# A change to a kernel

A Trainium2 kernel in Tile. Each change is traced through the code before it is run; then its result is given, and at the end why.

## The inputs

From the reference program:

~~~python
D_MODEL = 1024
BATCH = 1
SEQ = 256
DEPTH = 1
N_HEADS_A = 8
HEAD_DIM = 64
WIDTH_A = N_HEADS_A * HEAD_DIM
IDX_HEADS = 8
IDX_DIM = 64
TOPK_MAX = 256
N_HEADS_B = 8
WIDTH_B = N_HEADS_B * HEAD_DIM
N_BUCKETS = 32
MAX_DISTANCE = 128
PEER_HEADS = 8
N_KEYS = 128
N_EXPERTS = N_KEYS * N_KEYS
PEER_QDIM = 256
PEER_HALF = PEER_QDIM // 2
PEER_TOPK = 16
Q_BLOCK = 128
TOK_CHUNK = 128
EPS = 1e-6
IN_SPLIT_SIZES = (WIDTH_A, WIDTH_A, WIDTH_A,
                  IDX_HEADS * IDX_DIM, IDX_DIM, IDX_HEADS,
                  WIDTH_B, WIDTH_B, WIDTH_B,
                  D_MODEL, D_MODEL)
IN_WIDTH = 3 * WIDTH_A + IDX_HEADS * IDX_DIM + IDX_DIM + IDX_HEADS + 3 * WIDTH_B + 2 * D_MODEL
kernel_name = "hybrid_dsa_stickbreak_peer_block"
_drawn_inputs = setup_inputs
def setup_inputs(seed: int = 0) -> dict:
    key = jax.random.key(seed)
    ks = jax.random.split(key, 20)
    D = D_MODEL
    nrm = jax.random.normal
    x = nrm(ks[0], (BATCH, SEQ, D), jnp.float32)
    c = nrm(ks[1], (BATCH, D), jnp.float32)
    w_ada = nrm(ks[2], (DEPTH, D, 6 * D), jnp.float32) * (0.5 * D ** -0.5)
    b_ada = nrm(ks[3], (DEPTH, 6 * D), jnp.float32) * 0.01
    norm1_g = 1.0 + 0.05 * nrm(ks[4], (DEPTH, D), jnp.float32)
    norm2_g = 1.0 + 0.05 * nrm(ks[5], (DEPTH, D), jnp.float32)
    w_in = nrm(ks[6], (DEPTH, D, IN_WIDTH), jnp.float32) * D ** -0.5
    rel_bias = nrm(ks[7], (N_BUCKETS, N_HEADS_A), jnp.float32) * 0.5
    w_proj_a = nrm(ks[8], (DEPTH, WIDTH_A, D), jnp.float32) * WIDTH_A ** -0.5
    w_proj_b = nrm(ks[9], (DEPTH, WIDTH_B, D), jnp.float32) * WIDTH_B ** -0.5
    w_out = nrm(ks[10], (DEPTH, D, D), jnp.float32) * D ** -0.5
    peer_wq = nrm(ks[11], (DEPTH, D, PEER_HEADS * PEER_QDIM), jnp.float32) * D ** -0.5
    peer_sub_keys = nrm(ks[12], (DEPTH, PEER_HEADS, 2, N_KEYS, PEER_HALF), jnp.float32) * PEER_HALF ** -0.5
    peer_u = nrm(ks[13], (DEPTH, N_EXPERTS, D), jnp.float32) * D ** -0.5
    peer_v = nrm(ks[14], (DEPTH, N_EXPERTS, D), jnp.float32) * PEER_HEADS ** -0.5
    final_g = 1.0 + 0.05 * nrm(ks[15], (D,), jnp.float32)
    return {"x": x, "c": c, "w_ada": w_ada, "b_ada": b_ada, "norm1_g": norm1_g, "norm2_g": norm2_g,
            "w_in": w_in, "rel_bias": rel_bias, "w_proj_a": w_proj_a, "w_proj_b": w_proj_b,
            "w_out": w_out, "peer_wq": peer_wq, "peer_sub_keys": peer_sub_keys, "peer_u": peer_u,
            "peer_v": peer_v, "final_g": final_g}
def setup_inputs(seed=0):
    import zlib
    import numpy as np
    out = dict(_drawn_inputs(seed))
    spreads = {}
    factors = {'b_ada': 5.488, 'norm1_g': 4.382, 'norm2_g': 4.082, 'rel_bias': 3.143}
    for name, (base, spread) in spreads.items():
        noise = np.random.default_rng([zlib.crc32(name.encode()), seed]).standard_normal(out[name].shape)
        drawn = base * np.exp(spread * noise) if base else spread * noise
        out[name] = __import__('jax').numpy.asarray(drawn.astype(out[name].dtype))
    for name, factor in factors.items():
        out[name] = (out[name] * factor).astype(out[name].dtype)
    return out
~~~

## The kernel

This version passes the check below.

~~~python
import math
from contextlib import ExitStack
import numpy as np
import concourse.bass as bass
import concourse.tile as tile
from concourse import mybir
F32 = mybir.dt.float32
F32R = mybir.dt.float32r
F16 = mybir.dt.float16
BF = mybir.dt.bfloat16
U32 = mybir.dt.uint32
AF = mybir.ActivationFunctionType
OP = mybir.AluOpType
AX = mybir.AxisListType
PSUM = bass.MemoryType.PSUM
DRAM = bass.MemoryType.DRAM
P = 128
T = 256
D = 1024
ND = 8
EPS = 1e-6
NEG = -3.0e38
GONE = -3.3e38
MASK = -1.0e30
GS = 16384.0
N_BUCKETS = 32
IDX_SCALE = (64 ** -0.5) * (8 ** -0.5)
RAW_AHEAD = 4
SPLIT_AHEAD = 2
STASH = 46
class Stream:
    def __init__(self, nc, pools, items):
        self.nc, self.items = nc, items
        self.raw, self.hi, self.lo = pools
        self.raws, self.parts = {}, {}
        self.il = self.isp = self.ic = 0
    def load(self):
        src = self.items[self.il][1]
        t = self.raw.tile([P, D], F32, tag="raw", name="raw")
        self.nc.sync.dma_start(t, src)
        self.raws[self.il] = t
        self.il += 1
    def split(self):
        nc, i = self.nc, self.isp
        while self.il < min(len(self.items), i + RAW_AHEAD):
            self.load()
        kind, _, arg = self.items[i]
        raw = self.raws.pop(i)
        if kind == "vec":
            arg(raw)
        else:
            h = self.hi.tile([P, D], F32R, tag="h", name="wh")
            nc.scalar.activation(h, raw, AF.Copy)
            l = self.lo.tile([P, D], F32R, tag="l", name="wl")
            arg.tensor_sub(l, raw, h.bitcast(F32))
            self.parts[i] = (h, l)
        self.isp += 1
    def next(self):
        while self.items[self.ic][0] == "vec":
            if self.isp <= self.ic:
                self.split()
            self.ic += 1
        i, ahead = self.ic, 0
        while self.isp < len(self.items):
            if self.isp > i and sum(1 for k in self.parts if k > i) >= SPLIT_AHEAD:
                break
            self.split()
        self.ic += 1
        return self.parts.pop(i)
def body(tc, A, out, dbg=None):
    nc = tc.nc
    top = ExitStack()
    enter = top.enter_context
    enter(tc.manual_schedule())
    pool = lambda name, bufs, stack=enter, **k: stack(tc.tile_pool(name=name, bufs=bufs, **k))
    def tap(name, t):
        if dbg is not None and name in dbg:
            nc.sync.dma_start(dbg[name], t)
    cst = pool("cst", 1)
    ring = (pool("raw", RAW_AHEAD + 1), pool("hi", SPLIT_AHEAD + 2), pool("lo", SPLIT_AHEAD + 2))
    keep = pool("keep", 1)
    scr = pool("scr", 1, space=DRAM)
    mod = cst.tile([P, 48], F32, name="mod")
    par = cst.tile([P, 64], F32, name="par")
    def vec(j, after=None):
        def f(raw):
            nc.vector.tensor_tensor_reduce(junk, raw, cond, 1.0, par[:, j:j + 1], OP.mult, OP.add,
                                           accum_out=mod[:, j:j + 1])
            if after:
                after()
        return ("vec", A["ada"][j], f)
    V = nc.vector
    items = []
    for dt in range(ND):
        items += [vec(dt), vec(8 + dt, (lambda d: lambda: make_hn(d))(dt))]
        items += [("mat", A["w1"][dt, h], V) for h in range(2)]
    late = [vec(j) for j in range(16, 48)]
    for nm, n in (("w2", 29), ("wpa", 4), ("wpb", 4), ("wout", 8), ("wq", 16)):
        for i in range(n):
            items.append(("mat", A[nm][i], V))
            if late and (nm != "w2" or i >= 4):
                items.append(late.pop(0))
    assert not late
    n1, n2 = min(STASH - 2, 56), 36
    order, nu, nv = [], 0, 0
    while nv < 128:
        if nu < n1 or (nv == 64 and nu < 64 + n2):
            order.append(("u", nu))
            nu += 1
        elif nu <= nv:
            order.append(("u", nu))
            nu += 1
        else:
            order.append(("v", nv))
            nv += 1
            if nv > 64 and nu < 128:
                order.append(("u", nu))
                nu += 1
    k = 0
    for kind, i in order:
        first = (kind == "u" and (i < n1 or 64 <= i < 64 + n2))
        eng = nc.gpsimd if first and i % 2 == 0 else V
        items.append(("mat", A[kind][i], eng))
    S = Stream(nc, ring, items)
    ident = cst.tile([P, P], F32, name="ident")
    ones = cst.tile([P, P], F32, name="ones")
    nc.vector.memset(ones, 1.0)
    nc.gpsimd.affine_select(ident, ones, pattern=[[-1, P]], base=0, channel_multiplier=1,
                            compare_op=OP.is_equal, fill=0.0)
    low = cst.tile([P, P], F32, name="low")
    nc.gpsimd.affine_select(low, ones, pattern=[[-1, P]], base=0, channel_multiplier=1,
                            compare_op=OP.is_gt, fill=0.0)
    identb = cst.tile([P, P], BF, name="identb")
    nc.vector.tensor_copy(identb, ident)
    zb = cst.tile([P, P], BF, name="zb")
    nc.vector.memset(zb, 0.0)
    dmask = cst.tile([P, P], BF, name="dmask")
    nc.gpsimd.affine_select(dmask, zb, pattern=[[1, P]], base=0, channel_multiplier=-1,
                            compare_op=OP.is_gt, fill=MASK)
    iota = cst.tile([P, P], F32, name="iota")
    nc.gpsimd.iota(iota, pattern=[[1, P]], base=0, channel_multiplier=0, allow_small_or_imprecise_dtypes=True)
    iota16 = cst.tile([P, P], F16, name="iota16")
    nc.vector.tensor_copy(iota16, iota)
    iotab = cst.tile([P, 16], BF, name="iotab")
    nc.vector.tensor_copy(iotab, iota[:, :16])
    hh = keep.tile([P, ND, T], F32R, name="hh")
    hl = keep.tile([P, ND, T], F32R, name="hl")
    x2s = ExitStack()
    x2 = pool("x2p", 1, x2s.enter_context).tile([P, ND, T], F32, name="x2")
    mixs = ExitStack()
    mix = pool("mix", 1, mixs.enter_context)
    mw = pool("mw", 2, mixs.enter_context)
    cond = mix.tile([P, D], F32, name="cond")
    junk = mix.tile([P, D], BF, name="junk")
    nc.sync.dma_start(x2, A["xT"])
    nc.sync.dma_start(cond, A["c"].to_broadcast([P, D]))
    nc.sync.dma_start(par, A["par"])
    def rstd_of(ps, pl):
        v = pl.tile([P, T], F32, name="rv")
        nc.vector.tensor_scalar(v, ps, 1.0 / D, EPS, op0=OP.mult, op1=OP.add)
        s = pl.tile([P, T], F32, name="rs")
        nc.scalar.activation(s, v, AF.Sqrt)
        r = pl.tile([P, T], F32, name="rr")
        nc.vector.reciprocal(r, s)
        nc.vector.tensor_mul(s, r, r)
        nc.vector.scalar_tensor_tensor(v, s, -0.5, v, op0=OP.mult, op1=OP.mult)
        nc.vector.scalar_tensor_tensor(r, v, 1.5, r, op0=OP.add, op1=OP.mult)
        return r
    def three(ps, wh, wl, xh, xl, start, stop, **k):
        nc.tensor.matmul(ps, wh, xh, start=start, stop=False, **k)
        nc.tensor.matmul(ps, wh, xl, start=False, stop=False, **k)
        nc.tensor.matmul(ps, wl, xh, start=False, stop=stop, **k)
    xr = mix.tile([P, ND, T], F32, tag="b8", name="xr")
    g1 = cst.tile([P, 16], F32, name="g1")
    relb = mix.tile([N_BUCKETS, 8], F32, name="relb")
    oneh = mix.tile([N_BUCKETS, 384], F32, name="oneh")
    bias = mix.tile([P, 8, T], F32, tag="d8", name="bias")
    rscr = scr.tile([8, P, 385], F32, name="rscr")
    def make_hn(dt):
        nc.vector.scalar_tensor_tensor(g1[:, dt:dt + 1], mod[:, 8 + dt:9 + dt], 1.0, par[:, 48 + dt:49 + dt],
                                       op0=OP.add, op1=OP.mult)
        hn = mw.tile([P, T], F32, name="hn")
        nc.vector.tensor_scalar(hn, xr[:, dt], g1[:, dt:dt + 1], mod[:, dt:dt + 1], op0=OP.mult, op1=OP.add)
        nc.scalar.activation(hh[:, dt], hn, AF.Copy)
        nc.vector.tensor_sub(hl[:, dt], hn, hh[:, dt].bitcast(F32))
    p0s = ExitStack()
    p0 = pool("p0", 1, p0s.enter_context, space=PSUM)
    sq = mix.tile([P, ND, T], F32, tag="a8", name="sq")
    nc.scalar.activation(sq[:, :4], x2[:, :4], AF.Square)
    nc.scalar.activation(sq[:, 4:], x2[:, 4:], AF.Square)
    ss = p0.tile([P, 512], F32, name="ss")
    for dt in range(ND):
        nc.tensor.matmul(ss[:, :T], ones, sq[:, dt], start=dt == 0, stop=dt == ND - 1)
    rstd = rstd_of(ss[:, :T], mix)
    for dt in range(ND):
        nc.vector.tensor_mul(xr[:, dt], x2[:, dt], rstd)
    sg = mix.tile([P, D], F32, tag="r4", name="sg")
    nc.scalar.activation(sg, cond, AF.Sigmoid)
    nc.vector.tensor_mul(cond, cond, sg)
    nc.sync.dma_start(relb, A["relb"])
    nc.sync.dma_start(oneh, A["oneh"])
    relx = mix.tile([N_BUCKETS, 8, P], F32, tag="q4", name="relx")
    nc.vector.tensor_copy(relx, relb[:, :, None].to_broadcast([N_BUCKETS, 8, P]))
    for h in range(8):
        rb = p0.tile([P, 512], F32, tag=f"rb{h % 2}", name="rb")
        nc.tensor.matmul(rb[:, :384], relx[:, h], oneh, start=True, stop=True)
        rbs = mw.tile([P, 384], F32, tag="ex", name="rbs")
        nc.scalar.activation(rbs, rb[:, :384], AF.Copy)
        nc.sync.dma_start(rscr[h, :, :384], rbs)
        r = rscr[h]
        nc.sync.dma_start(bias[:, h], bass.AP(tensor=r.tensor, offset=r.offset + 127, ap=[[384, P], [1, T]]))
    p0s.close()
    p1s = ExitStack()
    p1 = pool("p1", 8, p1s.enter_context, space=PSUM)
    acc = [p1.tile([P, 512], F32, tag="a", name=f"a{i}") for i in range(8)]
    for dt in range(ND):
        for half in range(2):
            wh, wl = S.next()
            for jj in range(8):
                j = half * 8 + jj
                three(acc[j // 2][:, (j % 2) * T:(j % 2 + 1) * T], wh[:, jj * P:(jj + 1) * P],
                      wl[:, jj * P:(jj + 1) * P], hh[:, dt], hl[:, dt], dt == 0 and j % 2 == 0, dt == ND - 1,
                      skip_group_check=True)
    qi = mix.tile([P, 4, T], F32, tag="q4", name="qi")
    qa = mix.tile([P, 4, T], F32, name="qa")
    ka = mix.tile([P, 4, T], F32, name="ka")
    qb = mix.tile([P, 4, T], F32, name="qb")
    kb = mix.tile([P, 4, T], F32, name="kb")
    ki2 = mix.tile([P, T], F32, name="ki2")
    wiT = mix.tile([P, T], F32, name="wiT")
    c3 = lambda t, a: t[:, a:a + 2].rearrange("p a b -> p (a b)")
    nc.scalar.activation(ki2[:64], acc[2][:64, :T], AF.Copy)
    nc.scalar.activation(wiT[64:], acc[2][64:, :T], AF.Copy)
    nc.sync.dma_start(ki2[64:], ki2[:64])
    nc.vector.tensor_copy(c3(qi, 0), acc[0])
    nc.vector.tensor_copy(c3(qi, 2), acc[1])
    nc.scalar.activation(qa[:, 0], acc[2][:, T:], AF.Copy, scale=0.125)
    nc.scalar.activation(c3(qa, 1), acc[3], AF.Copy, scale=0.125)
    nc.scalar.activation(qa[:, 3], acc[4][:, :T], AF.Copy, scale=0.125)
    nc.vector.tensor_copy(ka[:, 0], acc[4][:, T:])
    nc.vector.tensor_copy(c3(ka, 1), acc[5])
    nc.vector.tensor_copy(ka[:, 3], acc[6][:, :T])
    nc.scalar.activation(qb[:, 0], acc[6][:, T:], AF.Copy, scale=0.125)
    nc.scalar.activation(c3(qb, 1), acc[7], AF.Copy, scale=0.125)
    p1s.close()
    tap("qi", qi)
    tap("qa", qa)
    tap("ka", ka)
    psm = pool("psm", 2, space=PSUM)
    pats = ExitStack()
    pat = pool("pat", 6, pats.enter_context, space=PSUM)
    at = lambda: pat.tile([P, 512], F32, tag="at", name="at")
    va = mix.tile([P, 2, 512], F32, name="va")
    vb = mix.tile([P, 2, 512], F32, name="vb")
    gate = [mix.tile([P, 8, T], F32, tag="b8", name="gateA"), mix.tile([P, 8, T], F32, tag="c8", name="gateB")]
    yh = [mix.tile([P, 4, T], F32R, name="yh0"), None]
    yl = [mix.tile([P, 4, T], F32R, name="yl0"), None]
    madd = [mix.tile([P, T], BF, name=f"madd{i}") for i in range(2)]
    def attention():
        wi = mix.tile([P, 2, 8], F32, name="wi")
        w = at()
        for tt in range(2):
            nc.tensor.transpose(w[:, tt * 64:tt * 64 + 64], wiT[64:, tt * P:(tt + 1) * P], ident[64:, 64:])
        nc.vector.tensor_copy(wi, w[:, :P].rearrange("p (a b) -> p a b", a=2)[:, :, :8])
        yield
        rels = {}
        for tt in (1, 0):
            n = (tt + 1) * P
            rel = mix.tile([P, 8, n], F32, tag="a8" if tt else "r4", name=f"rel{tt}")
            rels[tt] = rel
            per = 512 // n
            for h0 in range(0, 8, 2 * per):
                for e in range(2):
                    s = at()
                    r = slice(64 * e, 64 * e + 64)
                    for k in range(per):
                        nc.tensor.matmul(s[:, k * n:(k + 1) * n], qi[r, h0 // 2 + k, tt * P:(tt + 1) * P], ki2[r, :n],
                                         start=True, stop=True)
                    nc.scalar.activation(rel[:, h0 + e:h0 + 2 * per:2], s.rearrange("p (a b) -> p a b", a=per),
                                         AF.Relu)
                yield
        for tt in (1, 0):
            n = (tt + 1) * P
            rel = rels[tt]
            sc = mw.tile([P, T], F32, name="isc")[:, :n]
            nc.vector.tensor_scalar(sc, rel[:, 0], wi[:, tt, 0:1], 0.0, op0=OP.mult, op1=OP.add)
            for h in range(1, 8):
                nc.vector.scalar_tensor_tensor(sc, rel[:, h], wi[:, tt, h:h + 1], sc, op0=OP.mult, op1=OP.add)
            nc.vector.tensor_scalar(sc, sc, IDX_SCALE, None, op0=OP.mult)
            sm = mw.tile([P, T], F32, name="ism")[:, :n]
            nc.gpsimd.affine_select(sm, sc, pattern=[[-1, n]], base=tt * P, channel_multiplier=1,
                                    compare_op=OP.is_ge, fill=NEG)
            yield
            m8 = mw.tile([P, 8], F32, name="m8")
            for k in range(8):
                nc.vector.max(m8, sm)
                nc.vector.match_replace(sm, m8, sm, GONE)
                if k in (2, 5):
                    yield
            mk = mw.tile([P, T], BF, name="mk")[:, :n]
            nc.vector.tensor_scalar(mk, sm, GONE, MASK, op0=OP.not_equal, op1=OP.mult)
            nc.gpsimd.affine_select(madd[tt][:, :n], mk, pattern=[[-1, n]], base=tt * P, channel_multiplier=1,
                                    compare_op=OP.is_ge, fill=MASK)
            yield
        tap("madd", madd[1])
        units = [(tt, q) for tt in (1, 0) for q in range(2)]
        L, Pm = {}, {}
        def a1(i):
            tt, q = units[i]
            n, off = (tt + 1) * P, (1 - tt) * P
            lt = [at(), at()]
            for r in range(2):
                rr = slice(64 * r, 64 * r + 64)
                for e in range(2):
                    hp = 2 * q + e
                    nc.tensor.matmul(lt[r][:, e * T:e * T + n], qa[rr, hp, tt * P:(tt + 1) * P], ka[rr, hp, :n],
                                     start=True, stop=False)
                    nc.tensor.matmul(lt[r][:, e * T:e * T + n], identb, madd[tt][:, :n], start=False, stop=True)
            lg = mw.tile([P, 4, T], F32, tag="b4a", name="lg")
            st = mw.tile([P, 16], F32, name="st")
            for k in range(4):
                e, r = divmod(k, 2)
                nc.vector.tensor_tensor_reduce(lg[:, k, :n], lt[r][:, e * T:e * T + n], bias[:, 4 * q + k, off:off + n],
                                               1.0, NEG, OP.add, OP.max, accum_out=st[:, k:k + 1])
            nc.vector.tensor_scalar(st[:, 4:8], st[:, 0:4], -1.0, None, op0=OP.mult)
            for k in range(4):
                nc.scalar.activation(lg[:, k, :n], lg[:, k, :n], AF.Exp, bias=st[:, 4 + k:5 + k],
                                     accum_out=st[:, 8 + k:9 + k])
            nc.vector.reciprocal(st[:, 12:16], st[:, 8:12])
            for k in range(4):
                nc.vector.tensor_scalar(lg[:, k, :n], lg[:, k, :n], st[:, 12 + k:13 + k], None, op0=OP.mult)
            Pm[i] = lg
        def a2(i):
            tt, q = units[i]
            p = Pm.pop(i)
            ns = tt + 1
            pt = mw.tile([P, 8, P], F32, tag="b4b", name="pt")
            for e in range(2):
                tp = at()
                for k in range(2 * ns):
                    nc.tensor.transpose(tp[:, k * P:(k + 1) * P], p[:, 2 * e + k // ns, (k % ns) * P:(k % ns + 1) * P],
                                        ident)
                nc.scalar.activation(pt[:, e * 2 * ns:(e + 1) * 2 * ns].rearrange("p a b -> p (a b)"),
                                     tp[:, :2 * ns * P], AF.Copy)
            L[i] = pt
        def a3(i):
            tt, q = units[i]
            pt = L.pop(i)
            ns = tt + 1
            o = at()
            for k in range(4):
                e, r = divmod(k, 2)
                h = 4 * q + k
                for s in range(ns):
                    nc.tensor.matmul(o[64 * r:64 * r + 64, e * P:(e + 1) * P], va[:, s, h * 64:h * 64 + 64],
                                     pt[:, k * ns + s], start=s == 0, stop=s == ns - 1)
            ts = slice(tt * P, (tt + 1) * P)
            d = yh[0][:, 2 * q:2 * q + 2, ts]
            o3 = o[:, :T].rearrange("p (a b) -> p a b", a=2)
            nc.scalar.activation(d, o3, AF.Copy)
            nc.vector.tensor_sub(yl[0][:, 2 * q:2 * q + 2, ts], o3, d.bitcast(F32))
        for i in range(len(units) + 2):
            if i < len(units):
                a1(i)
            if 0 <= i - 1 < len(units):
                a2(i - 1)
            if 0 <= i - 2 < len(units):
                a3(i - 2)
            yield
        Z, E = {}, {}
        yh[1] = mix.tile([P, 4, T], F32R, tag="q4", name="yh1")
        yl[1] = mix.tile([P, 4, T], F32R, tag="r4", name="yl1")
        def b1(hp):
            lb = mw.tile([P, 2, 384], F32, tag="b4a", name="lb")
            lm = mw.tile([P, 2, 384], F32, tag="b4b", name="lm")
            ex = mw.tile([P, 2, 384], F32, name="ex")
            zs = []
            for r in range(2):
                rr = slice(64 * r, 64 * r + 64)
                z = at()
                zs.append(z)
                nc.tensor.matmul(z[:, :T], kb[rr, hp, :P], qb[rr, hp], start=True, stop=False, skip_group_check=True)
                nc.tensor.matmul(z[:, :P], identb, dmask, start=False, stop=True, skip_group_check=True)
                nc.tensor.matmul(z[:, T:384], kb[rr, hp, P:], qb[rr, hp, P:], start=True, stop=False,
                                 skip_group_check=True)
                nc.tensor.matmul(z[:, T:384], identb, dmask, start=False, stop=True, skip_group_check=True)
                nc.scalar.activation(ex[:, r], z[:, :384], AF.Abs)
            nc.scalar.activation(ex, ex, AF.Exp, scale=-1.0)
            nc.scalar.activation(ex, ex, AF.Ln, bias=1.0)
            for r in range(2):
                nc.vector.scalar_tensor_tensor(lb[:, r], zs[r][:, :384], 0.0, ex[:, r], op0=OP.min, op1=OP.subtract)
                nc.vector.tensor_sub(lm[:, r], lb[:, r], zs[r][:, :384])
            Z[hp] = (lb, lm)
        def b2(hp):
            lb, lm = Z.pop(hp)
            for r in range(2):
                s = at()
                nc.tensor.matmul(s[:, :T], low, lm[:, r, :T], start=True, stop=False, skip_group_check=True)
                nc.tensor.matmul(s[:, P:T], ones, lm[:, r, T:], start=False, stop=True, skip_group_check=True)
                nc.tensor.matmul(s[:, T:384], low, lm[:, r, T:], start=True, stop=True, skip_group_check=True)
                nc.vector.tensor_add(lb[:, r], lb[:, r], s[:, :384])
            nc.scalar.activation(lb, lb, AF.Exp)
            E[hp] = lb
        def b3(hp):
            a = E.pop(hp)
            o = at()
            for r in range(2):
                h = 2 * hp + r
                rr = slice(64 * r, 64 * r + 64)
                nc.tensor.matmul(o[rr, :T], vb[:, 0, h * 64:h * 64 + 64], a[:, r, :T], start=True, stop=False,
                                 skip_group_check=True)
                nc.tensor.matmul(o[rr, P:T], vb[:, 1, h * 64:h * 64 + 64], a[:, r, T:], start=False, stop=True,
                                 skip_group_check=True)
            nc.scalar.activation(yh[1][:, hp], o[:, :T], AF.Copy)
            nc.vector.tensor_sub(yl[1][:, hp], o[:, :T], yh[1][:, hp].bitcast(F32))
        for i in range(6):
            if i < 4:
                b1(i)
            if 0 <= i - 1 < 4:
                b2(i - 1)
            if 0 <= i - 2 < 4:
                b3(i - 2)
            yield
    bg = attention()
    steps = [0]
    def advance(gen):
        try:
            next(gen)
            steps[0] += 1
            return True
        except StopIteration:
            return False
    def col_piece(wh, wl, nk, xh, xl, o, jj):
        for k in range(nk):
            c = (jj * nk + k) * P
            three(o, wh[:, c:c + P], wl[:, c:c + P], xh[:, k], xl[:, k], k == 0, k == nk - 1)
    def val_piece(q, o2):
        wh, wl = S.next()
        for e in range(2):
            dt = 2 * q + e
            for tt in range(2):
                th, tl = hh[:, dt, tt * P:(tt + 1) * P], hl[:, dt, tt * P:(tt + 1) * P]
                mh, ml = wh[:, e * 512:(e + 1) * 512], wl[:, e * 512:(e + 1) * 512]
                nc.tensor.matmul(o2[tt], th, mh, start=dt == 0, stop=False)
                nc.tensor.matmul(o2[tt], th, ml, start=False, stop=False)
                nc.tensor.matmul(o2[tt], tl, mh, start=False, stop=dt == ND - 1)
    mm = lambda: psm.tile([P, 512], F32, tag="mm", name="mm")
    def values(dst):
        o2 = [mm(), mm()]
        for q in range(4):
            val_piece(q, o2)
            if q < 3:
                advance(bg)
        for tt in range(2):
            nc.scalar.activation(dst[:, tt], o2[tt], AF.Copy)
        advance(bg)
    def proj(dst, scale=1.0):
        wh, wl = S.next()
        o = mm()
        col_piece(wh, wl, ND, hh, hl, o[:, :T], 0)
        nc.scalar.activation(dst, o[:, :T], AF.Copy, scale=scale)
        advance(bg)
    values(va)
    proj(qb[:, 3], 0.125)
    for i in range(4):
        proj(kb[:, i])
    values(vb)
    for i in range(16):
        proj(gate[i // 8][:, i % 8])
    nc.scalar.activation(gate[0], gate[0], AF.Sigmoid)
    nc.scalar.activation(gate[1], gate[1], AF.Sigmoid)
    m1 = mix.tile([P, ND, T], F32, tag="a8", name="m1")
    ml = mix.tile([P, ND, T], F32R, name="ml")
    for i in range(4):
        wh, wl = S.next()
        o = mm()
        for jj in range(2):
            col_piece(wh, wl, 4, yh[0], yl[0], o[:, jj * T:(jj + 1) * T], jj)
        nc.vector.tensor_mul(c3(m1, 2 * i), o, c3(gate[0], 2 * i))
        advance(bg)
    while advance(bg):
        pass
    tap("yA", yh[0].bitcast(F32))
    tap("yB", yh[1].bitcast(F32))
    mh = mix.tile([P, ND, T], F32R, tag="d8", name="mh")
    for i in range(4):
        wh, wl = S.next()
        o = mm()
        for jj in range(2):
            col_piece(wh, wl, 4, yh[1], yl[1], o[:, jj * T:(jj + 1) * T], jj)
        m = mw.tile([P, 512], F32, name="m")
        nc.vector.tensor_mul(m, o, c3(gate[1], 2 * i))
        nc.vector.tensor_add(m, m, c3(m1, 2 * i))
        nc.scalar.activation(c3(mh, 2 * i), m, AF.Copy)
        nc.vector.tensor_sub(c3(ml, 2 * i), m, c3(mh, 2 * i).bitcast(F32))
    nc.vector.scalar_tensor_tensor(g1[:, 8:], mod[:, 32:40], 1.0, par[:, 56:64], op0=OP.add, op1=OP.mult)
    ss = at()
    sq = mix.tile([P, ND, T], F32, tag="c8", name="sq2")
    xr = mix.tile([P, ND, T], F32, tag="b8", name="xr2")
    for i in range(ND + 1):
        if i < ND:
            wh, wl = S.next()
            o = mm()
            col_piece(wh, wl, ND, mh, ml, o[:, :T], 0)
            nc.vector.scalar_tensor_tensor(x2[:, i], o[:, :T], mod[:, 16 + i:17 + i], x2[:, i], op0=OP.mult,
                                           op1=OP.add)
            nc.scalar.activation(sq[:, i], x2[:, i], AF.Square)
        if i > 0:
            nc.tensor.matmul(ss[:, :T], ones, sq[:, i - 1], start=i == 1, stop=i == ND)
    tap("x2", x2)
    rstd = rstd_of(ss[:, :T], mix)
    xscr = scr.tile([2, P, D], F32, name="xscr")
    gscr = scr.tile([8, P], F32, name="gscr")
    tp = at()
    nc.tensor.transpose(tp[:8, :P], mod[:, 40:48], ident)
    gr = mix.tile([8, P], F32, tag="rv", name="gr")
    nc.vector.tensor_copy(gr, tp[:8, :P])
    nc.sync.dma_start(gscr, gr)
    for q in range(4):
        tt, d0 = divmod(q * 512, D)
        tp = at()
        for e in range(4):
            nc.tensor.transpose(tp[:, e * P:(e + 1) * P], x2[:, d0 // P + e, tt * P:(tt + 1) * P], ident)
        xt = mw.tile([P, 512], F32, tag="m", name="xt")
        nc.scalar.activation(xt, tp, AF.Copy)
        nc.sync.dma_start(xscr[tt, :, d0:d0 + 512], xt)
    for dt in range(ND):
        nc.vector.tensor_mul(xr[:, dt], x2[:, dt], rstd)
        hn = mw.tile([P, T], F32, name="hn")
        nc.scalar.activation(hn, xr[:, dt], AF.Identity, bias=mod[:, 24 + dt:25 + dt], scale=g1[:, 8 + dt:9 + dt])
        nc.scalar.activation(hh[:, dt], hn, AF.Copy)
        nc.vector.tensor_sub(hl[:, dt], hn, hh[:, dt].bitcast(F32))
    pats.close()
    mixs.close()
    x2s.close()
    gps = pool("gps", 2, space=PSUM)
    scs = ExitStack()
    sps = pool("sps", 4, scs.enter_context, space=PSUM)
    main = pool("main", 1)
    work = pool("work", 2)
    stash = pool("stash", STASH)
    oneb = pool("oneb", 3)
    G = []
    i1T = main.tile([P, T], F32, name="i1T")
    i2T = main.tile([P, T], F32, name="i2T")
    i2T2 = main.tile([P, T], F32, name="i2T2")
    gh = main.tile([P, T], F32, name="gh")
    gl = main.tile([P, T], F32, name="gl")
    tks = ExitStack()
    tk = pool("tk", 1, tks.enter_context)
    tw = pool("tw", 2, tks.enter_context)
    sk = [tk.tile([P, D], F32, name=f"sk{i}") for i in range(2)]
    for i in range(2):
        nc.sync.dma_start(sk[i], A["sk"][i])
    V1 = [tk.tile([P, 8, 16], F32, name=f"V1{i}") for i in range(2)]
    V2 = [tk.tile([P, 8, 16], F32, name=f"V2{i}") for i in range(2)]
    I1 = [tk.tile([P, 8, 16], U32, name=f"I1{i}") for i in range(2)]
    I2 = [tk.tile([P, 8, 16], U32, name=f"I2{i}") for i in range(2)]
    TV = [tk.tile([P, 8, 16], F32, name=f"TV{i}") for i in range(2)]
    TP = [tk.tile([P, 8, 16], U32, name=f"TP{i}") for i in range(2)]
    scores = {}
    def top16(src, n, v, ix):
        tmp = tw.tile([P, T], F32, name="tmp")[:, :n]
        nc.vector.max(v[:, 0:8], src)
        nc.vector.max_index(ix[:, 0:8], v[:, 0:8], src)
        nc.vector.match_replace(tmp, v[:, 0:8], src, GONE)
        nc.vector.max(v[:, 8:16], tmp)
        nc.vector.max_index(ix[:, 8:16], v[:, 8:16], tmp)
    def lookup(sel, vals, o):
        eq = tw.tile([P, 8, 16, 16], BF, name="eq")
        for h in range(8):
            nc.vector.tensor_tensor(eq[:, h], sel[:, h, :, None].to_broadcast([P, 16, 16]),
                                    iotab[:, None, :].to_broadcast([P, 16, 16]), op=OP.is_equal)
            nc.vector.tensor_tensor(eq[:, h], eq[:, h], vals[:, h, None, :].to_broadcast([P, 16, 16]), op=OP.mult)
        nc.vector.tensor_reduce(o, eq, op=OP.add, axis=AX.X)
    def topk():
        for h in range(8):
            while h not in scores:
                yield 0
            s = scores.pop(h)
            for tt in range(2):
                top16(s[:, tt * 2], P, V1[tt][:, h], I1[tt][:, h])
                yield 1100
                top16(s[:, tt * 2 + 1], P, V2[tt][:, h], I2[tt][:, h])
                yield 1100
                cand = tw.tile([P, 16, 16], F32, name="cand")
                nc.vector.tensor_tensor(cand, V1[tt][:, h, :, None].to_broadcast([P, 16, 16]),
                                        V2[tt][:, h, None, :].to_broadcast([P, 16, 16]), op=OP.add)
                top16(cand.rearrange("p a b -> p (a b)"), T, TV[tt][:, h], TP[tt][:, h])
                yield 2000
        for tt in range(2):
            e = tw.tile([P, 8, 16], F32, name="e")
            nc.vector.tensor_tensor(e, TV[tt], TV[tt][:, :, 0:1].to_broadcast([P, 8, 16]), op=OP.subtract)
            nc.scalar.activation(e, e, AF.Exp)
            sm = tw.tile([P, 8], F32, name="sm")
            ab = tw.tile([P, 8, 16], U32, name="ab")
            sel = [tw.tile([P, 8, 16], BF, name=f"sel{i}") for i in range(2)]
            lst = [tw.tile([P, 8, 16], BF, name=f"lst{i}") for i in range(2)]
            nc.vector.tensor_scalar(ab, TP[tt], 4, None, op0=OP.logical_shift_right)
            nc.vector.tensor_copy(sel[0], ab)
            nc.vector.tensor_scalar(ab, TP[tt], 15, None, op0=OP.bitwise_and)
            nc.vector.tensor_copy(sel[1], ab)
            nc.vector.tensor_copy(lst[0], I1[tt])
            nc.vector.tensor_copy(lst[1], I2[tt])
            yield 1300
            nc.vector.tensor_reduce(sm, e, op=OP.add, axis=AX.X)
            nc.vector.reciprocal(sm, sm)
            nc.vector.tensor_tensor(e, e, sm[:, :, None].to_broadcast([P, 8, 16]), op=OP.mult)
            ix = [tw.tile([P, 8, 16], F32, name=f"ix{i}") for i in range(2)]
            for c in range(2):
                lookup(sel[c], lst[c], ix[c])
                yield 7000
            tp = gps.tile([P, 512], F32, tag="g", name="tp")
            for k, src in enumerate((ix[0], ix[1], e)):
                nc.tensor.transpose(tp[:, k * P:(k + 1) * P], src.rearrange("p a b -> p (a b)"), ident)
            ts = slice(tt * P, (tt + 1) * P)
            nc.scalar.activation(i1T[:, ts], tp[:, :P], AF.Copy)
            nc.scalar.activation(i2T[:, ts], tp[:, P:2 * P], AF.Copy)
            nc.scalar.activation(gl[:, ts], tp[:, 2 * P:3 * P], AF.Copy, scale=GS)
            g16 = tw.tile([P, P], F16, name="g16")
            nc.vector.tensor_copy(g16, gl[:, ts])
            nc.vector.tensor_copy(gh[:, ts], g16)
            nc.vector.tensor_sub(gl[:, ts], gl[:, ts], gh[:, ts])
            yield 700
        nc.vector.tensor_scalar(i2T2, i2T, -64.0, None, op0=OP.add)
        tap("i1T", i1T)
        tap("i2T", i2T)
        tap("gh", gh)
    def build(half):
        if not half:
            tks.close()
            G.append(pool("G", 1).tile([P, 64, T], F32, name="G"))
        ix2 = i2T2 if half else i2T
        prev = None
        for t0 in range(0, T + 8, 8):
            cur = None
            if t0 < T:
                o = oneb.tile([P, 8, T], F16, name="o")
                for k in range(8):
                    t = t0 + k
                    nc.vector.tensor_scalar(o[:, k, :P], iota16, i1T[:, t:t + 1], None, op0=OP.is_equal)
                    nc.vector.tensor_scalar(o[:, k, P:P + 64], iota16[:, :64], ix2[:, t:t + 1], gh[:, t:t + 1],
                                            op0=OP.is_equal, op1=OP.mult)
                    nc.vector.tensor_scalar(o[:, k, P + 64:], iota16[:, :64], ix2[:, t:t + 1], gl[:, t:t + 1],
                                            op0=OP.is_equal, op1=OP.mult)
                cur = (o, t0)
            if prev:
                o, tb = prev
                gp = gps.tile([P, 512], F32, tag="g", name="gp")
                for k in range(8):
                    d = gp[:, k * 64:(k + 1) * 64]
                    nc.tensor.matmul(d, o[:, k, :P], o[:, k, P:P + 64], start=True, stop=False)
                    nc.tensor.matmul(d, o[:, k, :P], o[:, k, P + 64:], start=False, stop=True)
                nc.scalar.activation(G[0][:, :, tb:tb + 8].rearrange("p i k -> p k i"),
                                     gp.rearrange("p (k i) -> p k i", k=8), AF.Copy, scale=1.0 / GS)
            prev = cur
            yield 2300
    def chain(*gens):
        for g in gens:
            yield from g
    state = {"left": 0.0}
    def run(gen, budget):
        state["left"] += budget
        while state["left"] > 0:
            try:
                c = next(gen)
            except StopIteration:
                state["left"] = 0.0
                return False
            if c == 0:
                state["left"] = 0.0
                return True
            state["left"] -= c
        return True
    bg = chain(topk(), build(0))
    qs = {}
    def score(h):
        sp = sps.tile([P, 512], F32, tag="s", name="sp")
        for tt in range(2):
            for c in range(2):
                nc.tensor.matmul(sp[:, (tt * 2 + c) * P:(tt * 2 + c + 1) * P], qs[c][:, tt * P:(tt + 1) * P],
                                 sk[h // 4][:, ((h % 4) * 2 + c) * P:((h % 4) * 2 + c + 1) * P], start=True, stop=True)
        s = tk.tile([P, 4, P], F32, name=f"s{h}")
        nc.scalar.activation(s.rearrange("p a b -> p (a b)"), sp, AF.Copy)
        scores[h] = s
        if h == 0:
            tap("s0", s)
    for j in range(16):
        wh, wl = S.next()
        o = mm()
        col_piece(wh, wl, ND, hh, hl, o[:, :T], 0)
        if j % 2 == 0 and j > 0:
            score(j // 2 - 1)
        q = tw.tile([P, T], F32, tag=f"q{j % 2}", name=f"q{j % 2}")
        nc.scalar.activation(q, o[:, :T], AF.Copy)
        qs[j % 2] = q
        run(bg, 1200)
    tiles = {}
    accs = []
    def u_tile(i):
        wh, wl = S.next()
        o = mm()
        col_piece(wh, wl, ND, hh, hl, o[:, :T], 0)
        g = stash.tile([P, T], F32, tag="ge", name="ge")
        nc.scalar.activation(g, o[:, :T], AF.Gelu)
        tiles[i] = g
    def coef(i):
        c = work.tile([P, T], F32, name="c")
        nc.vector.tensor_mul(c, tiles.pop(i), G[0][:, i % 64])
        ch = work.tile([P, T], F32R, name="ch")
        nc.scalar.activation(ch, c, AF.Copy)
        cl = work.tile([P, T], F32R, name="cl")
        nc.vector.tensor_sub(cl, c, ch.bitcast(F32))
        return ch, cl
    def v_tile(i, cc):
        ch, cl = cc
        wh, wl = S.next()
        for tt in range(2):
            ts = slice(tt * P, (tt + 1) * P)
            for k, (a, b) in enumerate(((ch, wh), (ch, wl), (cl, wh))):
                for half in range(2):
                    nc.tensor.matmul(accs[tt * 2 + half], a[:, ts], b[:, half * 512:(half + 1) * 512],
                                     start=i == 0 and k == 0, stop=i == 127 and k == 2, skip_group_check=True)
    score(7)
    nextc = {}
    for n, (kind, i) in enumerate(order):
        if kind == "u":
            u_tile(i)
            first = i < n1 or 64 <= i < 64 + n2
            if first:
                run(bg, 2000 if i % 2 == 0 else 1300)
        else:
            if i == 0:
                while run(bg, 3000):
                    pass
                scs.close()
                acp = pool("acp", 1, space=PSUM)
                accs = [acp.tile([P, 512], F32, name=f"acc{q}") for q in range(4)]
            if i == 64:
                while run(bg, 3000):
                    pass
            cc = nextc.pop(i) if i in nextc else coef(i)
            if i + 1 in tiles and i + 1 != 64:
                nextc[i + 1] = coef(i + 1)
            v_tile(i, cc)
            if i == 63:
                bg = build(1)
                state["left"] = 0.0
    raw = lambda nm: ring[0].tile([P, D], F32, tag="raw", name=nm)
    xt, g2, fg = [raw("xt0"), raw("xt1")], raw("g2"), raw("fg")
    nc.sync.dma_start(g2, gscr.rearrange("a b -> (a b)")[None, :].to_broadcast([P, D]))
    nc.sync.dma_start(fg, A["fg"].to_broadcast([P, D]))
    for tt in range(2):
        nc.sync.dma_start(xt[tt], xscr[tt])
    y = [ring[2].tile([P, D], F32, tag="l", name=f"y{tt}") for tt in range(2)]
    st = main.tile([P, 2, 8], F32, name="fst")
    for tt in range(2):
        for half in range(2):
            hs = slice(half * 512, (half + 1) * 512)
            nc.vector.tensor_mul(y[tt][:, hs], accs[tt * 2 + half], g2[:, hs])
            nc.vector.tensor_add(y[tt][:, hs], y[tt][:, hs], xt[tt][:, hs])
            nc.scalar.activation(xt[tt][:, hs], y[tt][:, hs], AF.Square, accum_out=st[:, tt, half:half + 1])
        a = st[:, tt]
        nc.vector.tensor_add(a[:, 2:3], a[:, 0:1], a[:, 1:2])
        nc.vector.tensor_scalar(a[:, 2:3], a[:, 2:3], 1.0 / D, EPS, op0=OP.mult, op1=OP.add)
        nc.scalar.activation(a[:, 3:4], a[:, 2:3], AF.Sqrt)
        nc.vector.reciprocal(a[:, 4:5], a[:, 3:4])
        nc.vector.tensor_mul(a[:, 5:6], a[:, 4:5], a[:, 4:5])
        nc.vector.scalar_tensor_tensor(a[:, 5:6], a[:, 5:6], -0.5, a[:, 2:3], op0=OP.mult, op1=OP.mult)
        nc.vector.scalar_tensor_tensor(a[:, 6:7], a[:, 5:6], 1.5, a[:, 4:5], op0=OP.add, op1=OP.mult)
        for half in range(2):
            hs = slice(half * 512, (half + 1) * 512)
            nc.vector.scalar_tensor_tensor(y[tt][:, hs], y[tt][:, hs], a[:, 6:7], fg[:, hs], op0=OP.mult, op1=OP.mult)
            nc.sync.dma_start(out[tt * P:(tt + 1) * P, hs], y[tt][:, hs])
    top.close()
def t5_buckets():
    n = np.maximum(255 - np.arange(384), 0)
    nf = np.maximum(n, 1).astype(np.float32)
    large = 16 + (np.log(nf / 16) / math.log(128 / 16) * 16).astype(np.int32)
    return np.where(n < 16, n, np.minimum(large, N_BUCKETS - 1))
def pack(i):
    C = np.ascontiguousarray
    f = {k: np.asarray(v) for k, v in i.items()}
    A = {}
    A["xT"] = C(f["x"][0].T.reshape(ND, P, T).transpose(1, 0, 2))
    A["c"] = C(f["c"])
    A["ada"] = C(f["w_ada"][0].T.reshape(48, P, D))
    A["par"] = C(np.concatenate([f["b_ada"][0].reshape(48, P).T, f["norm1_g"][0].reshape(8, P).T,
                                 f["norm2_g"][0].reshape(8, P).T], axis=1))
    w = f["w_in"][0]
    off = np.cumsum([0, 512, 512, 512, 512, 64, 8, 512, 512, 512, 1024, 1024])
    qa, ka, va, qi, ki, wi, qb, kb, vb, ga, gb = [w[:, a:b] for a, b in zip(off[:-1], off[1:])]
    z = np.zeros((D, 56), np.float32)
    w1 = np.concatenate([qi, ki, wi, z, qa, ka, qb[:, :384]], axis=1)
    A["w1"] = C(w1.reshape(ND, P, 2, D).transpose(0, 2, 1, 3))
    cols = lambda m: m.reshape(-1, P, m.shape[1] // P, P).transpose(2, 1, 0, 3).reshape(m.shape[1] // P, P, -1)
    vals = lambda m: m.reshape(4, 2, P, 512).transpose(0, 2, 1, 3).reshape(4, P, D)
    A["w2"] = C(np.concatenate([vals(va), cols(qb[:, 384:]), cols(kb), vals(vb), cols(ga), cols(gb)]))
    pair = lambda m: cols(m).reshape(4, 2, P, 512).transpose(0, 2, 1, 3).reshape(4, P, D)
    A["wpa"] = C(pair(f["w_proj_a"][0]))
    A["wpb"] = C(pair(f["w_proj_b"][0]))
    A["wout"] = C(cols(f["w_out"][0]))
    A["wq"] = C(cols(f["peer_wq"][0]))
    A["sk"] = C(f["peer_sub_keys"][0].transpose(3, 0, 1, 2).reshape(P, 2, D).transpose(1, 0, 2))
    A["u"] = C(f["peer_u"][0].reshape(P, P, ND, P).transpose(1, 3, 2, 0).reshape(P, P, D))
    A["v"] = C(f["peer_v"][0].reshape(P, P, D).transpose(1, 0, 2))
    A["fg"] = C(f["final_g"][None, :])
    A["relb"] = C(f["rel_bias"])
    A["oneh"] = (t5_buckets()[None, :] == np.arange(N_BUCKETS)[:, None]).astype(np.float32)
    return A
def kernel(**inputs):
    import concourse.bacc as _bacc
    from concourse.bass_utils import run_bass_kernel_spmd as _run
    nc = _bacc.Bacc("TRN2", target_bir_lowering=False, num_devices=1)
    arrays, aps = {}, {}
    for name, a in pack(inputs).items():
        arrays[f"in_{name}"] = a
        aps[name] = nc.dram_tensor(f"in_{name}", a.shape, mybir.dt.from_np(a.dtype), kind="ExternalInput").ap()
    o = nc.dram_tensor("out_0_dram", (T, D), F32, kind="ExternalOutput").ap()
    with tile.TileContext(nc) as tc:
        body(tc, aps, o)
    r = _run(nc, [arrays], core_ids=[0])
    return r.results[0]["out_0_dram"].reshape(1, T, D)
~~~

## The check

Each version is built for the chip and then run in the instruction-level simulator with its race detector on. The run must end, and the outputs must be finite and agree with the reference within bounds. A version can fail by a data race, a semaphore race, a deadlock, NaN or inf, wrong values, a read of memory that it has not written, or a refusal by the build. The simulator fills memory that was never written with NaN and refuses most reads of bytes that still belong to an earlier tile. Tile gives a tile its slot at its first write; tiles of one tag take their slots in the order in which the code first writes them, while other ready work may be reordered; a deadlock over slots is found when the kernel is built. The race detector takes semaphore waits and drains, with what follows from them, as order. Queue order serves between TensorE's matmuls and transposes, except in the row-tile case below; on another engine it does not order a compute instruction's write after an earlier compute instruction's read, whatever the distance. It also counts as data races, when nothing orders them, two engines on one PSUM bank and 32-partition quadrant, reads included; two matmuls from different row tiles of one tiling mode into one bank and quadrant; and two Pool instructions in which different Q7 cores both read or both write the same 16 partitions, the cores being counted from each operand's start partition. A wait on an engine's compute instruction covers its earlier compute instructions. Most reads of SBUF or PSUM bytes last written under another tensor's name are refused, padding included.

## Change 1, to the kernel above

~~~diff
--- before.py
+++ after.py
@@ -28,6 +28,7 @@
 RAW_AHEAD = 4
 SPLIT_AHEAD = 2
 STASH = 46
+TB = 8
 class Stream:
     def __init__(self, nc, pools, items):
         self.nc, self.items = nc, items
@@ -71,7 +72,7 @@
     nc = tc.nc
     top = ExitStack()
     enter = top.enter_context
-    enter(tc.manual_schedule())
+    pass
     pool = lambda name, bufs, stack=enter, **k: stack(tc.tile_pool(name=name, bufs=bufs, **k))
     def tap(name, t):
         if dbg is not None and name in dbg:
@@ -97,29 +98,31 @@
     late = [vec(j) for j in range(16, 48)]
     for nm, n in (("w2", 29), ("wpa", 4), ("wpb", 4), ("wout", 8), ("wq", 16)):
         for i in range(n):
-            items.append(("mat", A[nm][i], V))
+            items.append(("mat", A[nm][i], nc.gpsimd if nm == "wq" and i % 2 else V))
             if late and (nm != "w2" or i >= 4):
                 items.append(late.pop(0))
     assert not late
-    n1, n2 = min(STASH - 2, 56), 36
+    n1, n2 = STASH - 2, 26
     order, nu, nv = [], 0, 0
     while nv < 128:
-        if nu < n1 or (nv == 64 and nu < 64 + n2):
-            order.append(("u", nu))
+        if nu < n1 or (nv == 64 and nu < n2 + 64):
+            order.append(("u", nu, True))
             nu += 1
-        elif nu <= nv:
-            order.append(("u", nu))
+        elif nu < min(128, nv + 4):
+            order.append(("u", nu, False))
             nu += 1
         else:
-            order.append(("v", nv))
+            order.append(("v", nv, False))
             nv += 1
             if nv > 64 and nu < 128:
-                order.append(("u", nu))
+                order.append(("u", nu, False))
                 nu += 1
-    k = 0
-    for kind, i in order:
-        first = (kind == "u" and (i < n1 or 64 <= i < 64 + n2))
-        eng = nc.gpsimd if first and i % 2 == 0 else V
+    fill = 0
+    for kind, i, filler in order:
+        eng = V
+        if filler:
+            fill += 1
+            eng = V if fill % 3 == 0 else nc.gpsimd
         items.append(("mat", A[kind][i], eng))
     S = Stream(nc, ring, items)
     ident = cst.tile([P, P], F32, name="ident")
@@ -139,8 +142,6 @@
                             compare_op=OP.is_gt, fill=MASK)
     iota = cst.tile([P, P], F32, name="iota")
     nc.gpsimd.iota(iota, pattern=[[1, P]], base=0, channel_multiplier=0, allow_small_or_imprecise_dtypes=True)
-    iota16 = cst.tile([P, P], F16, name="iota16")
-    nc.vector.tensor_copy(iota16, iota)
     iotab = cst.tile([P, 16], BF, name="iotab")
     nc.vector.tensor_copy(iotab, iota[:, :16])
     hh = keep.tile([P, ND, T], F32R, name="hh")
@@ -206,9 +207,9 @@
         nc.tensor.matmul(rb[:, :384], relx[:, h], oneh, start=True, stop=True)
         rbs = mw.tile([P, 384], F32, tag="ex", name="rbs")
         nc.scalar.activation(rbs, rb[:, :384], AF.Copy)
-        nc.sync.dma_start(rscr[h, :, :384], rbs)
+        nc.gpsimd.dma_start(rscr[h, :, :384], rbs)
         r = rscr[h]
-        nc.sync.dma_start(bias[:, h], bass.AP(tensor=r.tensor, offset=r.offset + 127, ap=[[384, P], [1, T]]))
+        nc.gpsimd.dma_start(bias[:, h], bass.AP(tensor=r.tensor, offset=r.offset + 127, ap=[[384, P], [1, T]]))
     p0s.close()
     p1s = ExitStack()
     p1 = pool("p1", 8, p1s.enter_context, space=PSUM)
@@ -537,15 +538,17 @@
     scs = ExitStack()
     sps = pool("sps", 4, scs.enter_context, space=PSUM)
     main = pool("main", 1)
-    work = pool("work", 2)
+    work = pool("work", 3)
     stash = pool("stash", STASH)
-    oneb = pool("oneb", 3)
+    oneb = pool("oneb", 2)
     G = []
-    i1T = main.tile([P, T], F32, name="i1T")
-    i2T = main.tile([P, T], F32, name="i2T")
-    i2T2 = main.tile([P, T], F32, name="i2T2")
-    gh = main.tile([P, T], F32, name="gh")
-    gl = main.tile([P, T], F32, name="gl")
+    iota16 = main.tile([P, P, TB], F16, name="iota16")
+    nc.vector.tensor_copy(iota16, iota[:, :, None].to_broadcast([P, P, TB]))
+    i1T = main.tile([P, T], F16, name="i1T")
+    i2T = main.tile([P, T], F16, name="i2T")
+    i2T2 = main.tile([P, T], F16, name="i2T2")
+    gh = main.tile([P, T], F16, name="gh")
+    gl = main.tile([P, T], F16, name="gl")
     tks = ExitStack()
     tk = pool("tk", 1, tks.enter_context)
     tw = pool("tw", 2, tks.enter_context)
@@ -616,11 +619,10 @@
             ts = slice(tt * P, (tt + 1) * P)
             nc.scalar.activation(i1T[:, ts], tp[:, :P], AF.Copy)
             nc.scalar.activation(i2T[:, ts], tp[:, P:2 * P], AF.Copy)
-            nc.scalar.activation(gl[:, ts], tp[:, 2 * P:3 * P], AF.Copy, scale=GS)
-            g16 = tw.tile([P, P], F16, name="g16")
-            nc.vector.tensor_copy(g16, gl[:, ts])
-            nc.vector.tensor_copy(gh[:, ts], g16)
-            nc.vector.tensor_sub(gl[:, ts], gl[:, ts], gh[:, ts])
+            gt = tw.tile([P, P], F32, name="gt")
+            nc.scalar.activation(gt, tp[:, 2 * P:3 * P], AF.Copy, scale=GS)
+            nc.scalar.activation(gh[:, ts], gt, AF.Copy)
+            nc.vector.tensor_sub(gl[:, ts], gt, gh[:, ts])
             yield 700
         nc.vector.tensor_scalar(i2T2, i2T, -64.0, None, op0=OP.add)
         tap("i1T", i1T)
@@ -632,29 +634,31 @@
             G.append(pool("G", 1).tile([P, 64, T], F32, name="G"))
         ix2 = i2T2 if half else i2T
         prev = None
-        for t0 in range(0, T + 8, 8):
+        for t0 in range(0, T + TB, TB):
             cur = None
             if t0 < T:
-                o = oneb.tile([P, 8, T], F16, name="o")
-                for k in range(8):
-                    t = t0 + k
-                    nc.vector.tensor_scalar(o[:, k, :P], iota16, i1T[:, t:t + 1], None, op0=OP.is_equal)
-                    nc.vector.tensor_scalar(o[:, k, P:P + 64], iota16[:, :64], ix2[:, t:t + 1], gh[:, t:t + 1],
-                                            op0=OP.is_equal, op1=OP.mult)
-                    nc.vector.tensor_scalar(o[:, k, P + 64:], iota16[:, :64], ix2[:, t:t + 1], gl[:, t:t + 1],
-                                            op0=OP.is_equal, op1=OP.mult)
-                cur = (o, t0)
+                ts = slice(t0, t0 + TB)
+                bc = lambda a, n: a[:, None, ts].to_broadcast([P, n, TB])
+                o1 = oneb.tile([P, P, TB], F16, name="o1")
+                nc.vector.tensor_tensor(o1, iota16, bc(i1T, P), op=OP.is_equal)
+                o2 = oneb.tile([P, 2, 64, TB], F16, name="o2")
+                oh = oneb.tile([P, 64, TB], F16, name="oh")
+                nc.vector.tensor_tensor(oh, iota16[:, :64], bc(ix2, 64), op=OP.is_equal)
+                nc.vector.tensor_tensor(o2[:, 0], oh, bc(gh, 64), op=OP.mult)
+                nc.vector.tensor_tensor(o2[:, 1], oh, bc(gl, 64), op=OP.mult)
+                cur = (o1, o2, t0)
             if prev:
-                o, tb = prev
-                gp = gps.tile([P, 512], F32, tag="g", name="gp")
-                for k in range(8):
-                    d = gp[:, k * 64:(k + 1) * 64]
-                    nc.tensor.matmul(d, o[:, k, :P], o[:, k, P:P + 64], start=True, stop=False)
-                    nc.tensor.matmul(d, o[:, k, :P], o[:, k, P + 64:], start=False, stop=True)
-                nc.scalar.activation(G[0][:, :, tb:tb + 8].rearrange("p i k -> p k i"),
-                                     gp.rearrange("p (k i) -> p k i", k=8), AF.Copy, scale=1.0 / GS)
+                o1, o2, tb = prev
+                for q in range(0, TB, 8):
+                    gp = gps.tile([P, 512], F32, tag="g", name="gp")
+                    for k in range(8):
+                        d = gp[:, k * 64:(k + 1) * 64]
+                        nc.tensor.matmul(d, o1[:, :, q + k], o2[:, 0, :, q + k], start=True, stop=False)
+                        nc.tensor.matmul(d, o1[:, :, q + k], o2[:, 1, :, q + k], start=False, stop=True)
+                    nc.scalar.activation(G[0][:, :, tb + q:tb + q + 8].rearrange("p i k -> p k i"),
+                                         gp.rearrange("p (k i) -> p k i", k=8), AF.Copy, scale=1.0 / GS)
             prev = cur
-            yield 2300
+            yield 1700
     def chain(*gens):
         for g in gens:
             yield from g
@@ -694,7 +698,7 @@
         q = tw.tile([P, T], F32, tag=f"q{j % 2}", name=f"q{j % 2}")
         nc.scalar.activation(q, o[:, :T], AF.Copy)
         qs[j % 2] = q
-        run(bg, 1200)
+        run(bg, 1900 if j % 2 == 0 else 3000)
     tiles = {}
     accs = []
     def u_tile(i):
@@ -723,12 +727,13 @@
                                      start=i == 0 and k == 0, stop=i == 127 and k == 2, skip_group_check=True)
     score(7)
     nextc = {}
-    for n, (kind, i) in enumerate(order):
+    fill = 0
+    for kind, i, filler in order:
         if kind == "u":
             u_tile(i)
-            first = i < n1 or 64 <= i < 64 + n2
-            if first:
-                run(bg, 2000 if i % 2 == 0 else 1300)
+            if filler:
+                fill += 1
+                run(bg, 2600 - (1140 if fill % 3 == 0 else 0))
         else:
             if i == 0:
                 while run(bg, 3000):
~~~

### Trace

**Step 1. The diff, hunk by hunk.**
- `TB = 8` is a new constant.
- `enter(tc.manual_schedule())` becomes `pass`, so Tile orders the instructions itself.
- Odd `wq` items split on `nc.gpsimd`. `n1 = 44`, `n2 = 26`. `order` carries a third field, and u runs up to 4 ahead of v.
- `iota16` leaves `cst` and reappears in `main` as `[P, P, TB]` F16.
- The `rscr` write and the skewed `bias` read move to the gpsimd DMA queue.
- `work` goes to 3 slots and `oneb` to 2. `i1T`, `i2T`, `i2T2`, `gh`, `gl` become F16. `gt` replaces `g16`.
- `build` makes `o1`, `o2`, `oh` with broadcast `tensor_tensor` operations. Its matmuls read columns with a step of 8.
- The budgets in `run` and the filler counting change.

**Step 2. `order`.** With nv=0, u0..u43 are fillers. At nv=0, `nu < min(128, nv + 4)` reads 44 < 4, so v0 follows. The first later u is u44 at nv=41 (44 < 45). At nv=61, u64 comes before v61; by nv=63, u64..u66 exist. At nv=64, nu=67 < 90 gives fillers u67..u89. Then v64, u90, v65, u91 and so on, with u127 after v101. Every index appears once. `items` is built by the same loop over `order` that the main loop walks, so `S.next()` pairs correctly.

**Step 3. Does an early u64 let a coefficient read the wrong half of G?** At v63, tile 64 is now present, which could make `nextc[64]` read the first-half G at index 0. The condition `i + 1 in tiles and i + 1 != 64` excludes it. `bg = build(1)` is set after v63, and at i == 64 `while run(bg, 3000)` finishes it before `coef(64)`.

**Step 4. Slots in code order.**
- Stash: at most 44 tiles before v0, 26 at v64, and about 26 later, against 46.
- `oneb`: a trip writes the new `o1`/`o2` while `prev` holds the other slot, then the matmuls consume `prev`. The third trip takes the freed slot. Two are enough; the last trip (t0=256) allocates none.
- `work`: the current and next coefficients use two of three slots.

Could freer scheduling deadlock over slots? Tiles of one tag are first written in code order. The earliest unscheduled instruction can only be blocked by older tiles whose remaining readers come later in code, which would also block code order. No such case exists above.

**Step 5. Space, in bytes per partition, in the G phase.** raw 5×4096 = 20480; hi and lo 2×16384 = 32768; keep 16384; cst 192+256+3×512+3×256+512+32+64 = 3360. main 2048 + 5×512 + 64 = 4672; work 3×3072 = 9216; stash 47104; oneb 2×(2048+2048+1024) = 10240; G 65536. The total is 209760. The same sum for the passing code is 209504. The Trainium skill's SBUF page leaves about 208 KiB after the descriptor scratch, so about 3,100 remain. In the top-k phase `tk` is 30720 and `tw` 2×11808 = 23616, together 54336, below G's 65536.

**Step 6. The new `build`.** `iota16` is written by `tensor_copy` from `iota` broadcast along TB. `bc(i1T, P)` gives `[P,128,8]`, matching `o1`; `bc(ix2, 64)` matches `iota16[:, :64]` and `oh`. `o2[:, 0]` and `o2[:, 1]` are both written before any read. For k=0, `o1[:, :, 0]` is 128 columns with step 8 and `o2[:, 0, :, 0]` is 64, into 64 PSUM columns; k=7 ends at column 512, one bank. Both operands are F16. The partition stays in dim 0.

Values: indices up to 127 and differences down to -64 are exact in F16. `gt` is at most 16384, within F16 range. `gl` holds the residual in F16, and the old `o` tile rounded that residual to F16 as well. No precision is lost.

**Step 7. Does the early top-k close kill live tiles?** `tks.close()` is in `build(0)`, reached only after `topk` has consumed `scores[7]`, so after `score(7)` was traced. Larger budgets only yield 0 at missing scores.

**Step 8. The gpsimd DMAs.** The write covers columns 0..383 of a 385-pitch row. The read of row p covers columns 127−p to 382−p, so column 384 is never touched. No cast or transpose is involved. Order between the write and read must be a wait; DMA queue order would not serve, on either queue. The checked code passed the detector with the same addresses and tensor, which a missing edge would not have allowed, and Tile emits semaphores from the access history, whatever the queue.

**Step 9. GpSimd splits of `wq`.** `tensor_sub(l, raw, h.bitcast(F32))` is SBUF only, and all operands start at partition 0. The cores therefore stay on their own partitions.

**Step 10. Does losing the manual order break PSUM groups?** In `build`, every k issues `start=True` on one bank. If k=1's start ran between k=0's two matmuls, k=0's second would overwrite instead of adding, as the skill's PSUM page describes. The temptation is real: k=1's first matmul needs only `o2[:, 0]`, while k=0's second needs `o2[:, 1]`. `a1` is alike, with `madd` arriving late, and so is `col_piece` with `yl`. Tile tracks dependencies at bank level and gives two TensorE instructions of one bank queue order, meaning that they stay in traced order without a semaphore. On that reading, code order within the bank holds. The shared-bank `acc[j // 2]` groups need the same.

**Step 11. Row tiles and banks.** The 64-row pairs in `a1`, `b1` and the indexer write separate `at()` tiles per row half, and two live tiles never share a bank. Cross-engine accesses are serialised per bank. The F16 tensors are SBUF, so no narrow PSUM write appears.

**Step 12. Weighing.** Nothing certain fails. The riskiest new access is the second matmul of each `d` in `build`, together with the other shared-bank groups, now that the scheduler is free. The bank-level dependency order closes it. If that order covered only overlapping columns, k=1's start could run between k=0's two matmuls. The next risk is the space margin of 3232 bytes, which holds. The forecast is a pass.

Verdict before the run: it passes the check (chance of passing: 75 in 100).

### Result

The version passed the check.

## Why change 1 passed

A near version was refused by the build:

~~~text
ValueError: Not enough space for pool "mw" with 33.1875 kb per partition, max_allocated=0 in MemoryType.SB. There was 30.96875 kb per partition left
  Pool allocated at kernel.py:76
  line 823, in kernel: body(tc, aps, o)
  line 777, in body: top.close()
~~~

From that version to this one (the hunks that bear on the fault; 5 others are left out):

~~~diff
--- before.py
+++ after.py
@@ -29,5 +29,5 @@
 SPLIT_AHEAD = 2
 STASH = 46
-TB = 16
+TB = 8
 class Stream:
     def __init__(self, nc, pools, items):
@@ -141,6 +143,4 @@
     iota = cst.tile([P, P], F32, name="iota")
     nc.gpsimd.iota(iota, pattern=[[1, P]], base=0, channel_multiplier=0, allow_small_or_imprecise_dtypes=True)
-    iota16 = cst.tile([P, P, TB], F16, name="iota16")
-    nc.vector.tensor_copy(iota16, iota[:, :, None].to_broadcast([P, P, TB]))
     iotab = cst.tile([P, 16], BF, name="iotab")
     nc.vector.tensor_copy(iotab, iota[:, :16])
@@ -543,4 +543,6 @@
     oneb = pool("oneb", 2)
     G = []
+    iota16 = main.tile([P, P, TB], F16, name="iota16")
+    nc.vector.tensor_copy(iota16, iota[:, :, None].to_broadcast([P, P, TB]))
     i1T = main.tile([P, T], F16, name="i1T")
     i2T = main.tile([P, T], F16, name="i2T")
~~~

The easiest place to break was the mix phase, where `mw` must fit beside `cst`, the ring, `keep`, `x2` and `mix`. The near version held `iota16 = cst.tile([P, P, TB], F16, name="iota16")` with `TB = 16`: 128×16×2 = 4096 bytes, live from the start. Its message says `mw` needs 33.1875 kb and 30.96875 kb were left, a shortfall of 2272 bytes. The tile list confirms the need: one set of `mw` tags is 16992 bytes, and two make 33984.

This version declares `iota16` in `main`, which opens after `mixs.close()`. That returns 4096 bytes to the mix phase and leaves 1824 spare beyond `mw`. Lowering `TB` to 8 alone would have freed 2048, still 224 short (not run), so for `mw` the move is what decides. The rest of the printed diff allocates nothing before `mw`. In the passing kernel `iota16` was a 256-byte `[P, P]` tile, so `cst` could hold it.

In the later phase the tile sits beside `G`: the tiles add up to 209760 bytes against about 212992. The rule is that pools open at once must fit one partition; the message states it, the code gives the sizes, and the SBUF page gives the roughly 208 KiB.

On a chip. No chip run of this version is shown, and a pass in the simulator leaves that open.

The trace in hindsight. The deciding matter, where `iota16` lives while `mw` is open, was only listed in step 1 and never summed. Step 5's totals recount correctly: 209760, 209504, 30720 and 23616. It covered only the G and top-k phases. Step 12 is false in calling the next risk "the space margin of 3232 bytes": the mix phase is tighter, with 1824 left. Step 8's ordering leaned on the earlier pass and Tile's tracking; step 10 rested on a reading of Tile's queue order. The pass settles, for the simulator, that the skewed `rscr` read is ordered and the shared-bank groups survive without `manual_schedule`.

To carry over. When a constant tile grows by a new dimension, sum the bytes in every phase during which its pool is open; a tile needed only late can move to a pool opened after the tight phase closes.
